# Fused multi-layer transformer forward pass with split float32r matmuls

A Trainium2 kernel in Tile, and a series of changes to it. Each change is traced through the code, then its result is given.

The kernel keeps 256 tokens as two row tiles in `hres` and runs norms, feed-forward layers, attention mixers and cross attention over them. Weights arrive by DMA from the sync queue in pieces through a ring of `NRAW = 5` raw slots; ScalarE copies each piece to a float32r high part, VectorE subtracts to get the low part, and `NW = 4` block slots hold the pairs. `mm3` multiplies such pairs as three float32r matmuls that accumulate in one PSUM bank. While the program is traced, `Arena` hands out regions of two large SBUF tiles and `Banks` hands out eight PSUM tiles. The framework records each tile's accesses and generates the semaphores that order writes and reads between engines and DMA queues.

## The inputs

The reference program's inputs, by name, type and shape:

~~~text
x: float32 [1, 256, 1024]
ffn1_norm: float32 [1, 1024]
ffn1_w_gu: float32 [1, 1024, 5632]
ffn1_w_down: float32 [1, 2816, 1024]
mix_norm: float32 [1, 1024]
w_in: float32 [1, 1024, 5444]
b_gate: float32 [1, 2048]
q_norm_dsa: float32 [1, 64]
k_norm_dsa: float32 [1, 64]
q_norm_moba: float32 [1, 64]
k_norm_moba: float32 [1, 64]
w_branch_dsa: float32 [1, 512, 1024]
w_branch_moba: float32 [1, 512, 1024]
w_out: float32 [1, 1024, 1024]
ffn2_norm: float32 [1, 1024]
ffn2_w_gu: float32 [1, 1024, 5632]
ffn2_w_down: float32 [1, 2816, 1024]
rel_bias: float32 [32, 16]
mem_2: float32 [1, 256, 1024]
positions_2: int32 [1, 256]
norm_mix_2: float32 [2, 1024]
norm_cross_2: float32 [2, 1024]
norm_mem_2: float32 [2, 1024]
norm_mlp_2: float32 [2, 1024]
norm_final_2: float32 [1024]
mla_w_dkv_2: float32 [1, 1024, 704]
mla_g_q_2: float32 [1, 384]
mla_g_kv_2: float32 [1, 256]
mla_w_uq_2: float32 [1, 384, 1536]
mla_w_ukv_2: float32 [1, 256, 2048]
mla_w_o_2: float32 [1, 1024, 1024]
sb_w_qkv_2: float32 [1, 1024, 3072]
sb_w_o_2: float32 [1, 1024, 1024]
xa_w_q_2: float32 [2, 1024, 512]
xa_w_kv_2: float32 [2, 1024, 1024]
xa_w_o_2: float32 [2, 512, 1024]
mlp_w_in_2: float32 [2, 1024, 4096]
mlp_w_out_2: float32 [2, 4096, 1024]
~~~

## The kernel

This version passes the check below. Parts that the changes do not touch are left out, as marked.

~~~python
import math
from collections import deque
from contextlib import ExitStack
import numpy as np
import concourse.bass as bass
from concourse import mybir
FT = mybir.dt.float32
FR = mybir.dt.float32r
I32 = mybir.dt.int32
AF = mybir.ActivationFunctionType
OP = mybir.AluOpType
AX = mybir.AxisListType
EPS = 1e-6
BIG = -1e38
NEG = -1e30
GONE = -3e38
D = 1024
DFF = 2816
DMLP = 4096
NW = 4
PIECE = 1024
NRAW = 5
WARM = 50
class Arena:
    def __init__(self, tile, elems, slot):
        self.tile = tile
        self.SLOT = slot // 32
        self.n = elems // 32
        self.free_at = [0] * self.n
        self.used = [False] * self.n
        self.clock = 0
        self.live = 0
    def alloc(self, elems):
        n = -(-elems // 32)
        best = None
        for o in range(0, self.n - n + 1, self.SLOT if n >= self.SLOT else 4):
            if any(self.used[o:o + n]):
                continue
            s0 = o // self.SLOT * self.SLOT
            fresh = 0 if n >= self.SLOT else not any(self.used[s0:s0 + self.SLOT])
            key = (fresh, max(self.free_at[o:o + n]))
            if best is None or key < best[:2]:
                best = (*key, o)
        assert best is not None, f"arena is full: {n * 32} wanted, {self.live * 32} of {self.n * 32} live"
        o = best[2]
        for i in range(o, o + n):
            self.used[i] = True
        self.live += n
        return Buf(self, o, n, elems)
class Buf:
    def __init__(self, arena, o, n, elems):
        self.arena, self.o, self.n = arena, o, n
        self.ap = arena.tile[:, o * 32:o * 32 + elems]
    def v(self, pat=None, **kw):
        return self.ap if pat is None else self.ap.rearrange(pat, **kw)
    def free(self):
        a = self.arena
        a.clock += 1
        for i in range(self.o, self.o + self.n):
            a.used[i] = False
            a.free_at[i] = a.clock
        a.live -= self.n
class Banks:
    def __init__(self, tiles):
        self.tiles = tiles
        self.free_list = deque(range(len(tiles)))
    def alloc(self):
        assert self.free_list, "no PSUM bank"
        return Bank(self, self.free_list.popleft())
class Bank:
    def __init__(self, pool, i):
        self.pool, self.i = pool, i
        self.ap = pool.tiles[i]
    def free(self):
        self.pool.free_list.append(self.i)
class Block:
    pass
class Stream:
    def __init__(self, nc, raw, high, low, plan):
        self.nc, self.raw, self.high, self.low = nc, raw, high, low
        self.plan = plan
        self.pieces = [(b, o, src, shape) for b, (_, ps) in enumerate(plan) for (o, src, shape) in ps]
        self.loaded = 0
        self.split_piece = 0
        self.prepared = 0
        self.taken = 0
        self.free_slots = deque(range(NW))
        self.slots = {}
    def load(self, n):
        for _ in range(n):
            self._load()
    def start(self, n):
        for _ in range(n):
            self._prep()
    def _raw(self, j, shape):
        n = int(np.prod(shape))
        ap = self.raw[:, (j % NRAW) * PIECE:(j % NRAW) * PIECE + n]
        if len(shape) == 2:
            ap = ap.rearrange("p (a b) -> p a b", a=shape[0])
        return ap
    def _load(self):
        j = self.loaded
        if j < len(self.pieces):
            _, _, src, shape = self.pieces[j]
            self.nc.sync.dma_start(self._raw(j, shape), src)
            self.loaded += 1
    def _prep(self):
        b = self.prepared
        s = self.free_slots.popleft()
        self.slots[b] = s
        while self.split_piece < len(self.pieces) and self.pieces[self.split_piece][0] == b:
            j = self.split_piece
            _, o, _, shape = self.pieces[j]
            n = int(np.prod(shape))
            r = self._raw(j, (n,))
            h = self.high[:, s * 2048 + o:s * 2048 + o + n]
            lo = self.low[:, s * 2048 + o:s * 2048 + o + n]
            self.nc.scalar.activation(h, r, AF.Copy)
            self.nc.vector.tensor_sub(lo, r, h.bitcast(FT))
            self.split_piece += 1
            self._load()
        self.prepared += 1
    def next(self, key):
        assert self.plan[self.taken][0] == key, (self.plan[self.taken][0], key)
        b = self.taken
        self.taken += 1
        blk = Block()
        s = self.slots.pop(b)
        n = max(o + int(np.prod(sh)) for o, _, sh in self.plan[b][1])
        hi = self.high[:, s * 2048:s * 2048 + n]
        lo = self.low[:, s * 2048:s * 2048 + n]
        blk.h, blk.l = hi, lo
        def view(pat, **kw):
            return hi.rearrange(pat, **kw), lo.rearrange(pat, **kw)
        def done():
            self.free_slots.append(s)
            while self.free_slots and self.prepared < len(self.plan):
                self._prep()
        blk.view, blk.done = view, done
        return blk
def row_view(w, r0, nk, c0, n):
    ncol = w.shape[-1]
    return bass.AP(tensor=w.tensor, offset=w.offset + r0 * ncol + c0, ap=[[ncol, 128], [128 * ncol, nk], [1, n]])
def blk_rows(w, r0, nk, c0, n):
    step = max(1, PIECE // n)
    ps = []
    for k in range(0, nk, step):
        m = min(step, nk - k)
        ps.append((k * n, row_view(w, r0 + k * 128, m, c0, n), (m, n)))
    return ps
def col_blocks(key, w, c0, n, nk=8):
    return [(key, blk_rows(w, k * 128, min(4, nk - k), c0, n)) for k in range(0, nk, 4)]
def make_plan(a):
    plan = []
    def ffn(key, gu, down, n):
        gu, down = gu[0], down[0]
        def U(c):
            for k in (0, 4):
                plan.append((key + "u", [(0, row_view(gu, k * 128, 4, c * 256, 256), (4, 256)),
                                         (1024, row_view(gu, k * 128, 4, DFF + c * 256, 256), (4, 256))]))
        def Dn(c):
            plan.append((key + "d", blk_rows(down, c * 256, 2, 0, 1024)))
        for c in range(n):
            U(c)
            if c >= 2:
                Dn(c - 2)
        Dn(n - 2)
        Dn(n - 1)
    def mlp(key, wi, wo):
        for c in range(9):
            if c < 8:
                plan.extend(col_blocks(key + "u", wi, c * 512, 512))
            if c >= 1:
                for k in (0, 2):
                    plan.append((key + "d", blk_rows(wo, ((c - 1) * 4 + k) * 128, 2, 0, 1024)))
    def rows_out(key, w, nk):
        for k in range(0, nk, 2):
            plan.append((key, blk_rows(w, k * 128, 2, 0, 1024)))
    def cross(key, i):
        plan.extend(col_blocks(key + "q", a["xa_w_q_2"][i], 0, 512))
        if i:
            for c in (0, 256):
                plan.append((key + "k", blk_rows(a["xa_w_kv_2"][i], 0, 8, c, 256)))
        plan.extend(col_blocks(key + "v", a["xa_w_kv_2"][i], 512, 512))
        rows_out(key + "o", a["xa_w_o_2"][i], 4)
# ... lines 186 to 209 left out
    def uq_part(k, h0, nh, c0, n):
        return bass.AP(tensor=uq.tensor, offset=uq.offset + k * 128 * 1536 + h0 * 192 + c0,
                       ap=[[1536, 128], [192, nh], [1, n]])
# ... lines 213 to 229 left out
class Side:
    def __init__(self, width):
        self.width = width
        self.queue = deque()
        self.active = []
    def add(self, *gens):
        self.queue.extend(gens)
# ... lines 237 to 252 left out
    def drain(self):
        while self.queue or self.active:
            self.step()
def fused_kernel(ctx, tc, a, out):
    nc = tc.nc
    PE, ACT, DVE, POOL = nc.tensor, nc.scalar, nc.vector, nc.gpsimd
    ctx.enter_context(tc.manual_schedule())
    sb = ctx.enter_context(tc.tile_pool(name="sb", bufs=1))
    psp = ctx.enter_context(tc.tile_pool(name="ps", bufs=1, space=bass.MemoryType.PSUM))
    drp = ctx.enter_context(tc.tile_pool(name="dr", bufs=1, space=bass.MemoryType.DRAM))
    raw = sb.tile([128, NRAW * PIECE], FT, name="raw")
    wh = sb.tile([128, NW * 2048], FR, name="wh")
    wl = sb.tile([128, NW * 2048], FR, name="wl")
    hres = sb.tile([128, 2, D], FT, name="hres")
    gain = sb.tile([128, D], FT, name="gain")
    FRN = 12416
    FTN = 14720
    fr_tile = sb.tile([128, FRN], FR, name="fr_tile")
    ft_tile = sb.tile([128, FTN], FT, name="ft_tile")
    fr = Arena(fr_tile, FRN, 2048)
    ft = Arena(ft_tile, FTN, 1024)
    banks = Banks([psp.tile([128, 512], FT, name=f"bank{i}") for i in range(8)])
    identf = sb.tile([128, 128], FT, name="identf")
    identr = sb.tile([128, 128], FR, name="identr")
    mhalf = sb.tile([128, 8], FT, name="mhalf")
    cmask = sb.tile([128, 256], FT, name="cmask")
    tri = sb.tile([128, 128], FT, name="tri")
    mones = sb.tile([128, 128], FT, name="mones")
    smask = sb.tile([128, 128], FR, name="smask")
    hgain = sb.tile([128, 4], FT, name="hgain")
    cq = sb.tile([128, 2, 64], FT, name="cq")
    sq = sb.tile([128, 2, 64], FT, name="sq")
    ck = sb.tile([128, 2, 64], FT, name="ck")
    sk = sb.tile([128, 2, 64], FT, name="sk")
    bvec = drp.tile([16, 512], FT, name="bvec")
    bskew = drp.tile([16, 128 * 385], FT, name="bskew")
    def bcast_row(src, n, off=0):
        return bass.AP(tensor=src.tensor, offset=src.offset + off, ap=[[0, 128], [1, n]])
    W = Stream(nc, raw, wh, wl, make_plan(a))
    nc.sync.dma_start(hres[:, 0, 0:512], a["x"][0, 0:128, 0:512])
    nc.sync.dma_start(hres[:, 0, 512:1024], a["x"][0, 0:128, 512:1024])
    nc.sync.dma_start(gain, bcast_row(a["ffn1_norm"], D))
    W.load(2)
    nc.sync.dma_start(hres[:, 1, :], a["x"][0, 128:256, :])
    W.load(NRAW - 2)
    jp = ft.alloc(128)
    POOL.iota(jp.ap.bitcast(I32), pattern=[[1, 128]], base=0, channel_multiplier=-1)
    DVE.tensor_scalar(identf, jp.ap.bitcast(I32), 0.0, None, op0=OP.is_equal)
    DVE.memset(mhalf, -0.5)
    DVE.tensor_scalar(identr, jp.ap.bitcast(I32), 0.0, None, op0=OP.is_equal)
    def small_loads():
        for i, nm in enumerate(("q_norm_dsa", "k_norm_dsa", "q_norm_moba", "k_norm_moba")):
            g = a[nm]
            for s in range(2):
                POOL.dma_start(hgain[s * 64:(s + 1) * 64, i:i + 1],
                               bass.AP(tensor=g.tensor, offset=g.offset, ap=[[1, 64], [1, 1]]))
        DVE.memset(rb.ap[0:64], NEG)
        POOL.dma_start(rb.ap[0:32], a["rel_bias"])
        POOL.dma_start(oh.ap[0:33], a["onehot"])
        POOL.dma_start(pi.ap.bitcast(I32), bass.AP(tensor=a["positions_2"].tensor, offset=a["positions_2"].offset,
                                                   ap=[[1, 128], [128, 2]]))
        POOL.dma_start(fi.ap, bcast_row(a["inv_freq"], 32))
    rb, oh, pi, fi = ft.alloc(16), ft.alloc(384), ft.alloc(2), ft.alloc(32)
    def late_consts():
        DVE.memset(cmask[:, 0:128], 0.0)
        DVE.tensor_scalar(cmask[:, 128:256], jp.ap.bitcast(I32), 0.0, BIG, op0=OP.is_gt, op1=OP.mult)
        DVE.tensor_scalar(tri, jp.ap.bitcast(I32), 0.0, -1.0, op0=OP.is_le, op1=OP.mult)
        DVE.memset(mones, -1.0)
        DVE.tensor_scalar(smask, jp.ap.bitcast(I32), 0.0, NEG, op0=OP.is_le, op1=OP.mult)
        jp.free()
        for i in (0, 2):
            POOL.tensor_scalar(hgain[:, i:i + 1], hgain[:, i:i + 1], 0.125, None, op0=OP.mult)
        p = banks.alloc()
        PE.matmul(p.ap[0:16, 0:384], rb.ap[0:33], oh.ap[0:33], start=True, stop=True)
        bs = ft.alloc(384)
        ACT.activation(bs.ap[0:16], p.ap[0:16, 0:384], AF.Copy)
        p.free()
        POOL.dma_start(bvec[:, 0:384], bs.ap[0:16])
        POOL.dma_start(bass.AP(tensor=bskew.tensor, offset=bskew.offset, ap=[[128 * 385, 16], [385, 128], [1, 383]]),
                       bass.AP(tensor=bvec.tensor, offset=bvec.offset, ap=[[512, 16], [0, 128], [1, 383]]))
        rb.free()
        oh.free()
        bs.free()
        pf = ft.alloc(2)
        DVE.tensor_copy(pf.ap, pi.ap.bitcast(I32))
        c1 = 6.28125
        c2 = math.floor((2 * math.pi - c1) * 2 ** 22) / 2 ** 22
        c3 = float(np.float32(2 * math.pi - c1 - c2))
        magic = 12582912.0
        scale = 192.0 ** -0.5
        ang = ft.alloc(64)
        av = ang.v("p (t f) -> p t f", t=2)
        for t in range(2):
            DVE.tensor_scalar(av[:, t, :], fi.ap, pf.ap[:, t:t + 1], None, op0=OP.mult)
        kk, rr, tr = ft.alloc(64), ft.alloc(64), ft.alloc(64)
        for which in (0, 1):
            DVE.tensor_scalar(kk.ap, ang.ap, 1.0 / (2 * math.pi), 0.25 * which, op0=OP.mult, op1=OP.add)
            DVE.tensor_scalar(kk.ap, kk.ap, magic, None, op0=OP.add)
            DVE.tensor_scalar(kk.ap, kk.ap, magic, None, op0=OP.subtract)
            DVE.scalar_tensor_tensor(rr.ap, kk.ap, -c1, ang.ap, op0=OP.mult, op1=OP.add)
            DVE.scalar_tensor_tensor(rr.ap, kk.ap, -c2, rr.ap, op0=OP.mult, op1=OP.add)
            DVE.scalar_tensor_tensor(rr.ap, kk.ap, -c3, rr.ap, op0=OP.mult, op1=OP.add)
            if which:
                DVE.tensor_scalar(rr.ap, rr.ap, math.pi / 2, None, op0=OP.add)
            DVE.tensor_scalar(rr.ap, rr.ap, 3.1415925, -3.1415925, op0=OP.min, op1=OP.max)
            ACT.activation(tr.ap, rr.ap, AF.Sin)
            tv = tr.v("p (t f) -> p t f", t=2)
            dst = (sk, sq) if which == 0 else (ck, cq)
            sign = -1.0 if which == 0 else 1.0
            DVE.tensor_scalar(dst[0][:, :, 0:32], tv, sign, None, op0=OP.mult)
            DVE.tensor_scalar(dst[0][:, :, 32:64], tv, 1.0, None, op0=OP.mult)
            DVE.tensor_scalar(dst[1][:, :, 0:32], tv, sign * scale, None, op0=OP.mult)
            DVE.tensor_scalar(dst[1][:, :, 32:64], tv, scale, None, op0=OP.mult)
        for b in (pi, fi, pf, ang, kk, rr, tr):
            b.free()
    def load_gain(src, off=0):
        POOL.dma_start(gain, bcast_row(src, D, off))
    def mm3(o, ah, al, bh, bl, first, last):
        PE.matmul(o, ah, bh, start=first, stop=False)
        PE.matmul(o, ah, bl, start=False, stop=False)
        PE.matmul(o, al, bh, start=False, stop=last)
    class Pair:
        def __init__(self, nk):
            self.nk = nk
            self.bh, self.bl = fr.alloc(nk * 256), fr.alloc(nk * 256)
            self.h = self.bh.v("p (t k c) -> p t k c", t=2, k=nk)
            self.l = self.bl.v("p (t k c) -> p t k c", t=2, k=nk)
        def st(self, t, k):
            return self.h[:, t, k, :], self.l[:, t, k, :]
        def both(self, k):
            return self.h[:, :, k, :], self.l[:, :, k, :]
        def put(self, t, k0, nk, src):
            h, lo = self.h[:, t, k0:k0 + nk, :], self.l[:, t, k0:k0 + nk, :]
            s = src.rearrange("p (k c) -> p k c", k=nk)
            ACT.activation(h, s, AF.Copy)
            DVE.tensor_sub(lo, s, h.bitcast(FT))
        def free(self):
            self.bh.free()
            self.bl.free()
    class Norm:
        def __init__(self, t, x, dst):
            self.t, self.x, self.dst = t, x, dst
            self.ss = ft.alloc(4)
            self.xn = ft.alloc(D)
        def square(self, n):
            s = slice(n * 512, (n + 1) * 512)
            ACT.activation(self.xn.ap[:, s], self.x[:, s], AF.Square, scale=1.0 / 32,
                           accum_out=self.ss.ap[:, n:n + 1])
        def scale(self):
            s = self.ss.ap
            POOL.tensor_scalar(s[:, 2:3], s[:, 0:1], s[:, 1:2], EPS, op0=OP.add, op1=OP.add)
            POOL.tensor_tensor(s[:, 3:4], s[:, 2:3], mhalf[:, 0:1], op=OP.pow)
            for n in range(2):
                c = slice(n * 512, (n + 1) * 512)
                DVE.scalar_tensor_tensor(self.xn.ap[:, c], self.x[:, c], s[:, 3:4], gain[:, c],
                                         op0=OP.mult, op1=OP.mult)
        def tr(self):
            for n in range(2):
                p = banks.alloc()
                for j in range(4):
                    k = n * 4 + j
                    PE.transpose(p.ap[:, j * 128:(j + 1) * 128], self.xn.ap[:, k * 128:(k + 1) * 128], identf)
                self.dst.put(self.t, n * 4, 4, p.ap)
                p.free()
            self.xn.free()
            self.ss.free()
    class Boundary:
        def __init__(self, factor, next_gain, dst=None):
            self.factor, self.next_gain = factor, next_gain
            self.dst = dst
            self.norms = [None, None]
            self.release = None
        def resid(self, t, n, bank):
            s = slice(n * 512, (n + 1) * 512)
            DVE.scalar_tensor_tensor(hres[:, t, s], bank.ap, self.factor, hres[:, t, s], op0=OP.mult, op1=OP.add)
            bank.free()
        def square(self, t, n):
            if self.norms[t] is None:
                if self.dst is None:
                    self.dst = Pair(8)
                self.norms[t] = Norm(t, hres[:, t, :], self.dst)
            self.norms[t].square(n)
        def scale(self, t):
            self.norms[t].scale()
            if t == 1 and self.next_gain is not None:
                self.next_gain()
        def tr(self, t):
            self.norms[t].tr()
            if t == 1 and self.release:
                self.release()
    def final_rows(blks, lhs, t, n, bank, start, mid=None):
        m = len(blks) * 2
        for i, b in enumerate(blks):
            h, lo = b.view("p (k c) -> p k c", k=2)
            s = slice(n * 512, (n + 1) * 512)
            if mid and i == len(blks) - 1:
                mid()
            for k in range(2):
                ah, al = lhs(t, i, k)
                mm3(bank.ap, ah, al, h[:, k, s], lo[:, k, s], start and i == 0 and k == 0, i * 2 + k == m - 1)
    def finish(run, bd, release):
        for n in range(2):
            bk = run(0, n)
# ... lines 456 to 465 left out
        bd.release = release
    def chunk(key, act, n, bd=None, evac=None, nk=8, width=4, view=None, step=None, fine=False):
        pb = [banks.alloc(), banks.alloc()]
        o = [p.ap[:, 0:n] for p in pb]
        nb = nk // width
        def part(b, t, i):
            h, lo = view(b) if view else b.view("p (k c) -> p k c", k=width)
            for k in range(width):
                ah, al = act.st(t, i * width + k)
                mm3(o[t], ah, al, h[:, k], lo[:, k], i == 0 and k == 0, i == nb - 1 and k == width - 1)
                if fine and k == width // 2 - 1:
                    step()
        if bd is not None:
            bs = [W.next(key) for _ in range(nb)]
            for i, b in enumerate(bs):
                if i == nb - 1:
                    h, lo = view(b) if view else b.view("p (k c) -> p k c", k=width)
                    for k in range(width):
                        if k == (width // 2 if n == 512 else width - 1):
                            bd.tr(1)
                        ah, al = act.st(0, i * width + k)
                        mm3(o[0], ah, al, h[:, k], lo[:, k], i == 0 and k == 0, k == width - 1)
                else:
                    part(b, 0, i)
            evac(0, pb[0])
            for i, b in enumerate(bs):
                part(b, 1, i)
            evac(1, pb[1])
            for b in bs:
                b.done()
        else:
            for i in range(nb):
                b = W.next(key)
                for t in range(2):
                    part(b, t, i)
                    if i == nb - 1:
                        evac(t, pb[t])
                    if step:
                        step()
                b.done()
    def wide(act, bks, groups, blk, i, nb, width=4, step=None):
        for q, (p, half, cols) in enumerate(groups):
            for k in range(width):
                wH, wL = cols(blk, k)
                ah, al = act.both(i * width + k)
                o = p.ap[:, half * 256:(half + 1) * 256]
                PE.matmul(o, wH, ah, start=i == 0 and k == 0 and half == 0, stop=False, skip_group_check=True)
                PE.matmul(o, wH, al, start=False, stop=False, skip_group_check=True)
                PE.matmul(o, wL, ah, start=False, stop=i == nb - 1 and k == width - 1, skip_group_check=True)
            if step and q % 2:
                step()
    def hidden_parts(T, x, k0, nk):
        h = T.h[:, :, k0:k0 + nk, :].rearrange("p t k c -> p k t c")
        lo = T.l[:, :, k0:k0 + nk, :].rearrange("p t k c -> p k t c")
        v = x.ap.rearrange("p (k t c) -> p k t c", k=nk, t=2)
        ACT.activation(h, v, AF.Copy)
        DVE.tensor_sub(lo, v, h.bitcast(FT))
    def ffn(key, act, bd_in, bd_out, next_set, mid=None, beside=None, NC=11):
        acc = {}
        hT = {}
        pend = []
        def step():
            if pend:
                pend.pop(0)()
        def first():
            hid = [None, None]
            def evac(t, p):
                x = hid[t] = ft.alloc(256)
                ACT.activation(x.ap, p.ap[:, 0:256], AF.Silu)
                DVE.tensor_mul(x.ap, x.ap, p.ap[:, 256:512])
                p.free()
            def tr():
                p = banks.alloc()
                T = hT[0] = Pair(2)
                for t in range(2):
                    for k in range(2):
                        PE.transpose(p.ap[:, (t * 2 + k) * 128:(t * 2 + k + 1) * 128],
                                     hid[t].ap[:, k * 128:(k + 1) * 128], identf)
                    hid[t].free()
                ACT.activation(T.bh.ap, p.ap, AF.Copy)
                DVE.tensor_sub(T.bl.ap, p.ap, T.bh.ap.bitcast(FT))
                p.free()
            def view(b):
                return b.view("p (g k c) -> p k g c", g=2, k=4)
            chunk(key + "u", act, 512, bd=bd_in, evac=evac, view=view)
            pend.append(tr)
        def U(c):
            pg, pu = banks.alloc(), banks.alloc()
            def cols(g, j):
                s = slice(j * 128, (j + 1) * 128)
                def f(b, k):
                    h, lo = b.view("p (g k c) -> p g k c", g=2, k=4)
                    return h[:, g, k, s], lo[:, g, k, s]
                return f
            groups = [((pg, pu)[g], j, cols(g, j)) for g in range(2) for j in range(2)]
            bs = []
            for i in range(2):
                b = W.next(key + "u")
                wide(act, None, groups, b, i, 2, step=step)
                if i == 0:
                    b.done()
            x = ft.alloc(512)
            ACT.activation(x.ap, pg.ap, AF.Silu)
            DVE.tensor_mul(x.ap, x.ap, pu.ap)
            pg.free()
            pu.free()
            b.done()
            def parts():
                hT[c] = Pair(2)
                hidden_parts(hT[c], x, 0, 2)
                x.free()
            pend.append(parts)
        def down_part(c, b, t, first):
            h, lo = b.view("p (k c) -> p k c", k=2)
            for k in range(2):
                ah, al = hT[c].st(t, k)
                for n in range(2):
                    s = slice(n * 512, (n + 1) * 512)
                    mm3(acc[t, n].ap, ah, al, h[:, k, s], lo[:, k, s], first and k == 0, False)
        first()
        for t in range(2):
            for n in range(2):
                acc[t, n] = banks.alloc()
        for c in range(1, NC):
            U(c)
            if c == 4 and mid:
                mid()
            if beside and c >= 2:
                next(beside, None)
            if c >= 2:
                b = W.next(key + "d")
                down_part(c - 2, b, 0, c == 2)
                step()
                down_part(c - 2, b, 1, c == 2)
                b.done()
                hT.pop(c - 2).free()
        act.free()
        ACT.preload_act_table_set(next_set)
        bs = [W.next(key + "d"), W.next(key + "d")]
        def run(t, n, mid=None):
            final_rows(bs, lambda t, i, k: hT[NC - 2 + i].st(t, k), t, n, acc[t, n], False, mid)
            return acc[t, n]
        def release():
            for b in bs:
                b.done()
            for c in (NC - 2, NC - 1):
                hT.pop(c).free()
        finish(run, bd_out, release)
    def mlp(key, act, bd_in, bd_out):
        acc = {}
        hT = {}
        pend = []
        def step():
            if pend:
                pend.pop(0)()
        def first():
            hid = [None, None]
            def evac(t, p):
                x = hid[t] = ft.alloc(512)
                ACT.activation(x.ap, p.ap, AF.Relu)
                DVE.tensor_mul(x.ap, x.ap, x.ap)
                p.free()
            def tr(t):
                if 0 not in hT:
                    hT[0] = Pair(4)
                x = hid[t]
                p = banks.alloc()
                for k in range(4):
                    PE.transpose(p.ap[:, k * 128:(k + 1) * 128], x.ap[:, k * 128:(k + 1) * 128], identf)
                x.free()
                hT[0].put(t, 0, 4, p.ap)
                p.free()
            chunk(key + "u", act, 512, bd=bd_in, evac=evac)
            pend.extend([lambda: tr(0), lambda: tr(1)])
        def U(c):
            pb = [banks.alloc(), banks.alloc()]
            def cols(j):
                s = slice(j * 128, (j + 1) * 128)
                def f(b, k):
                    h, lo = b.view("p (k c) -> p k c", k=4)
                    return h[:, k, s], lo[:, k, s]
                return f
            groups = [(pb[j // 2], j % 2, cols(j)) for j in range(4)]
            for i in range(2):
                b = W.next(key + "u")
                wide(act, None, groups, b, i, 2, step=step)
                if i == 0:
                    b.done()
            xs = []
            for p in pb:
                x = ft.alloc(512)
                ACT.activation(x.ap, p.ap, AF.Relu)
                DVE.tensor_mul(x.ap, x.ap, x.ap)
                p.free()
                xs.append(x)
            b.done()
            def parts(j):
                if c not in hT:
                    hT[c] = Pair(4)
                hidden_parts(hT[c], xs[j], j * 2, 2)
                xs[j].free()
            pend.extend([lambda: parts(0), lambda: parts(1)])
        def down_part(c, b, i, t):
            h, lo = b.view("p (k c) -> p k c", k=2)
            for k in range(2):
                ah, al = hT[c].st(t, i * 2 + k)
                for n in range(2):
                    s = slice(n * 512, (n + 1) * 512)
                    mm3(acc[t, n].ap, ah, al, h[:, k, s], lo[:, k, s], c == 0 and i == 0 and k == 0, False)
# ... lines 675 to 688 left out
        bs = [W.next(key + "d"), W.next(key + "d")]
        def run(t, n, mid=None):
            final_rows(bs, lambda t, i, k: hT[7].st(t, i * 2 + k), t, n, acc[t, n], False, mid)
            return acc[t, n]
        def release():
            for b in bs:
                b.done()
            hT.pop(7).free()
        finish(run, bd_out, release)
    def softmax_rows(ps, add, L, nm, c0, n, col):
        DVE.tensor_tensor_reduce(out=L[:, c0:c0 + n], in0=ps[:, c0:c0 + n], in1=add, op0=OP.add, op1=OP.min,
                                 scale=-1.0, scalar=3e38, accum_out=nm[:, col:col + 1])
    def exp_rows(L, nm, c0, n, col):
        ACT.activation(L[:, c0:c0 + n], L[:, c0:c0 + n], AF.Exp, bias=nm[:, col:col + 1], scale=-1.0,
                       accum_out=nm[:, 2 + col:3 + col])
    def causal_finish(S, add0, add1, v_at, put, done_add=lambda: None):
# ... lines 705 to 720 left out
        PT = ft.alloc(384)
# ... lines 722 to 734 left out
        def __init__(self, pair, k, half=None):
            self.pair, self.k = pair, k
            self.rows = slice(0, 128) if half is None else slice(half * 64, half * 64 + 64)
        def __call__(self, o):
            h, lo = self.pair.both(self.k)
            h, lo = h[self.rows], lo[self.rows]
            s = o.ap[self.rows, 0:256].rearrange("p (t c) -> p t c", t=2)
            ACT.activation(h, s, AF.Copy)
            DVE.tensor_sub(lo, s, h.bitcast(FT))
    def mixer(act, bd_in, bd_out):
        heads, chain, norms = Side(6), Side(1), Side(4)
        def step():
            norms.step()
            heads.step()
            chain.step()
# ... lines 750 to 752 left out
        def idx_evac(t, p):
            x = idx[t] = ft.alloc(388)
            ACT.activation(x.ap[:, 0:320], p.ap[:, 0:320], AF.Copy)
            ACT.activation(x.ap[:, 320:384], p.ap[:, 256:320], AF.Copy)
            ACT.activation(x.ap[:, 384:388], p.ap[:, 320:324], AF.Copy)
            p.free()
        def indexer():
# ... lines 760 to 771 left out
            for t in range(2):
                n = 128 * (t + 1)
                acc[t] = ft.alloc(n)
                for s in range(2):
# ... lines 776 to 779 left out
                    R = ft.alloc(2 * n)
# ... lines 781 to 802 left out
            ready.add("msel")
        def qk_evac(dst, tag, col):
            def f(t, p):
                ss, y, junk = ft.alloc(16), ft.alloc(512), ft.alloc(64)
# ... lines 807 to 829 left out
            return f
        def v_evac(dst, tag):
            def f(t, p):
                ACT.activation(dst.ap[:, t * 512:(t + 1) * 512], p.ap, AF.Copy)
                p.free()
                ready.add((tag, "v", t))
            return f
        order = [("b", h) for h in range(8)] + [("a", h) for h in range(8)]
        def load_bias(i):
            if i < 16:
                w, h = order[i]
                bias[i] = ft.alloc(256)
                hb = h + (0 if w == "a" else 8)
                s = bskew[hb:hb + 1, :]
                POOL.dma_start(bias[i].ap, bass.AP(tensor=s.tensor, offset=s.offset + 127, ap=[[384, 128], [1, 256]]))
        def head(i):
# ... lines 846 to 852 left out
            S = banks.alloc()
# ... lines 854 to 857 left out
            B = bias.pop(i)
# ... lines 859 to 862 left out
        g = {}
        def gate_chunk(c, bd=None):
            w, n = c // 2, c % 2
            s = slice(n * 512, (n + 1) * 512)
            if n == 0:
                for t in range(2):
                    g[t, w] = ft.alloc(D)
            def evac(t, p):
                DVE.tensor_add(g[t, w].ap[:, s], p.ap, gain[:, s])
                p.free()
            chunk("g", act, 512, bd=bd, evac=evac, step=step)
        def sigmoid(w):
            for n in range(2):
                for t in range(2):
                    c = slice(n * 512, (n + 1) * 512)
                    ACT.activation(g[t, w].ap[:, c], g[t, w].ap[:, c], AF.Sigmoid)
# ... lines 879 to 921 left out
        def mix_tr(t, n):
            p = banks.alloc()
            for j in range(4):
                c = n * 512 + j * 128
                PE.transpose(p.ap[:, j * 128:(j + 1) * 128], g[t, 0].ap[:, c:c + 128], identf)
            mT.put(t, n * 4, 4, p.ap)
            p.free()
# ... lines 929 to 942 left out
        def after():
            count[0] += 1
            if count[0] in (2, 4):
                pend.pop(0)()
# ... lines 947 to 950 left out
        bs = [W.next("wo"), W.next("wo")]
        def part(t, o, i, b):
            h, lo = b.view("p (k c) -> p k c", k=4)
            for k in range(4):
                ah, al = mT.st(t, i * 4 + k)
                mm3(o.ap, ah, al, h[:, k], lo[:, k], i == 0 and k == 0, i == 1 and k == 3)
# ... lines 957 to 985 left out
        def release():
            bs[0].done()
            bs[1].done()
            mT.free()
        bd_out.release = release
    def rows_finish(key, oT, bd_out, step=None, nk=8):
        acc = {}
        for t in range(2):
# ... lines 994 to 1007 left out
        return acc
    def rows_last(key, oT, acc, bd_out, step=None, nk=8):
        bs = [W.next(key), W.next(key)]
        def run(t, n, mid=None):
            final_rows(bs, lambda t, i, k: oT.st(t, nk - 4 + i * 2 + k), t, n, acc[t, n], nk == 4, mid)
            return acc[t, n]
        def release():
            for b in bs:
                b.done()
            oT.free()
        finish(run, bd_out, release)
    def mla(act, bd_in, bd_out, mem):
# ... lines 1020 to 1035 left out
        def evac_a(t, p):
# ... lines 1037 to 1045 left out
            p.free()
            def tr():
                q = banks.alloc()
                for j in range(3):
                    PE.transpose(q.ap[:, j * 128:(j + 1) * 128], y.ap[:, j * 128:(j + 1) * 128], identf)
                if t == 0:
                    lat["kv"] = Pair(2)
                lat["kv"].put(t, 0, 2, q.ap[:, 0:256])
                ACT.activation(kpv[:, t, :], q.ap[:, 256:384], AF.Copy)
                q.free()
                y.free()
            pend.append(tr)
        def evac_b(t, p):
            y = ft.alloc(384)
            lat_norm(p, 384, y, 0)
            p.free()
            def tr():
                q = banks.alloc()
                for j in range(3):
                    PE.transpose(q.ap[:, j * 128:(j + 1) * 128], y.ap[:, j * 128:(j + 1) * 128], identf)
                if t == 0:
                    lat["q"] = Pair(3)
                lat["q"].put(t, 0, 3, q.ap[:, 0:384])
                q.free()
                y.free()
# ... lines 1071 to 1073 left out
        def step():
            if pend:
                pend.pop(0)()
# ... lines 1077 to 1106 left out
        def head(h):
# ... lines 1108 to 1110 left out
            S = banks.alloc()
# ... lines 1112 to 1172 left out
    mem_rstd = sb.tile([128, 4], FT, name="mem_rstd")
# ... lines 1174 to 1223 left out
    def cross(key, act, bd_in, bd_out, mem):
# ... lines 1225 to 1230 left out
        def evac_q(t, p):
            y = qn[t] = ft.alloc(512)
            ACT.activation(y.ap, p.ap, AF.Copy, scale=128.0 ** -0.5)
            p.free()
# ... lines 1235 to 1248 left out
        def head(h):
            S = banks.alloc()
# ... lines 1251 to 1268 left out
            PT = ft.alloc(512)
# ... lines 1270 to 1286 left out
        def evac_v(t, p):
            ACT.activation(vv[:, t, :, :], p.ap.rearrange("p (h c) -> p h c", h=4), AF.Copy)
            p.free()
# ... lines 1290 to 1297 left out
    def sb_mixer(act, bd_in, bd_out, mem):
# ... lines 1299 to 1329 left out
        for half in range(2):
            V = ft.alloc(1024)
            vv = V.v("p (t h c) -> p t h c", t=2, h=4)
            frees.append(V)
            def evac_v(t, p):
                ACT.activation(vv[:, t], p.ap.rearrange("p (h c) -> p h c", h=4), AF.Copy)
                p.free()
# ... lines 1337 to 1340 left out
            for j in range(2):
                T = {}
                for w in ("sq", "sk"):
# ... lines 1344 to 1352 left out
                    T[w] = ft.alloc(512)
                    ACT.activation(T[w].ap, p.ap, AF.Copy, scale=128.0 ** -0.5 if w == "sq" else 1.0)
                    p.free()
                    b.done()
                left = [2]
                def last(T=T, left=left):
                    left[0] -= 1
                    if not left[0]:
                        T["sq"].free()
                        T["sk"].free()
# ... lines 1363 to 1368 left out
        side.add(mem_prep(1, mem))
        acc = rows_finish("so", oT, bd_out, side.step)
        side.drain()
        for b in frees:
            b.free()
        rows_last("so", oT, acc, bd_out)
    class Last(Boundary):
        def tr(self, t):
            n = self.norms[t]
            if t == 1:
                self.release()
            for c in range(2):
                s = slice(c * 512, (c + 1) * 512)
                nc.sync.dma_start(out[0, t * 128:(t + 1) * 128, s], n.xn.ap[:, s])
            n.xn.free()
            n.ss.free()
        def square(self, t, n):
            if self.norms[t] is None:
                self.norms[t] = Norm(t, hres[:, t, :], None)
            self.norms[t].square(n)
    def gains(src, i=0):
        return lambda: load_gain(src, i * D)
    b0 = Boundary(1.0, gains(a["mix_norm"]))
    warm = banks.alloc()
    for _ in range(WARM):
        PE.transpose(warm.ap[:, 0:128], identf, identf)
    warm.free()
    for t in range(2):
        for n in range(2):
            b0.square(t, n)
        b0.scale(t)
        if t == 0:
            b0.tr(0)
        W.start(1)
    b1 = Boundary(0.5, gains(a["b_gate"], 1))
    small_loads()
    ffn("f1", b0.dst, b0, b1, "sigmoid_and_others", mid=late_consts)
    b2 = Boundary(1.0, gains(a["norm_mix_2"]))
    mixer(b1.dst, b1, b2)
    b3 = Boundary(0.5, gains(a["norm_cross_2"]))
    mem = Memory()
    ffn("f2", b2.dst, b2, b3, "natural_log_exp_and_others", beside=mem_prep(0, mem))
    b4 = Boundary(1.0, gains(a["norm_mlp_2"]))
    mla(b3.dst, b3, b4, mem)
    b5 = Boundary(1.0, gains(a["norm_mix_2"], 1))
    cross("x0", b4.dst, b4, b5, mem)
    b6 = Boundary(1.0, gains(a["norm_cross_2"], 1))
    mlp("m0", b5.dst, b5, b6)
    b7 = Boundary(1.0, gains(a["norm_mlp_2"], 1))
    sb_mixer(b6.dst, b6, b7, mem)
    b8 = Boundary(1.0, gains(a["norm_final_2"]))
    cross("x1", b7.dst, b7, b8, mem)
    b9 = Last(1.0, None)
    mlp("m1", b8.dst, b8, b9)
    b9.tr(1)
_INS = ['x', 'ffn1_norm', 'ffn1_w_gu', 'ffn1_w_down', 'mix_norm', 'w_in', 'b_gate', 'q_norm_dsa', 'k_norm_dsa',
        'q_norm_moba', 'k_norm_moba', 'w_branch_dsa', 'w_branch_moba', 'w_out', 'ffn2_norm', 'ffn2_w_gu',
# ... lines 1426 to 1428 left out
def constants():
    inv = (10000.0 ** (-np.arange(0, 64, 2, dtype=np.float64) / 64)).astype(np.float32)[None, :]
    hot = np.zeros((33, 384), np.float32)
    for j in range(383):
        d = 255 - j
        if d < 0:
            b = 32
        elif d < 16:
            b = d
        else:
            b = min(31, 16 + int(math.log(d / 16) / math.log(8.0) * 16))
        hot[b, j] = 1.0
    hot[32, 383] = 1.0
    return {"inv_freq": inv, "onehot": hot}
def build(arrays):
    import concourse.bacc as bacc
    import concourse.tile as tile
    nc = bacc.Bacc("TRN2", target_bir_lowering=False, num_devices=1)
    a = {k[3:]: nc.dram_tensor(k, v.shape, mybir.dt.from_np(v.dtype), kind="ExternalInput").ap()
         for k, v in arrays.items()}
    out = nc.dram_tensor("out_0", (1, 256, D), FT, kind="ExternalOutput").ap()
# ... lines 1450 to 1453 left out
def kernel(**inputs):
    from concourse.bass_utils import run_bass_kernel_spmd
    arrays = {"in_" + k: np.ascontiguousarray(inputs[k]) for k in _INS}
    arrays.update({"in_" + k: v for k, v in constants().items()})
    nc = build(arrays)
    r = run_bass_kernel_spmd(nc, [arrays], core_ids=[0])
    return r.results[0]["out_0"]
~~~

## The check

Each version is built for the chip and then run in the instruction-level simulator with its race detector on. The run must end, and the outputs must be finite and agree with the reference within bounds. A version can fail by a data race (a PSUM bank conflict among them), a semaphore race, a deadlock, NaN or inf, wrong values, a read of memory that it has not written, or a refusal by the build. The simulator fills memory that was never written with NaN and refuses most reads of bytes that still belong to an earlier tile. Tile gives a tile its slot at its first write; tiles of one tag take their slots in the order in which the code first writes them, while other ready work may be reordered; a deadlock over slots is found when the kernel is built.

## Change 1, to the kernel above

This one passes the check and is taken as given; a later change starts from it.

~~~diff
--- before.py
+++ after.py
@@ -104,22 +104,26 @@
             _, _, src, shape = self.pieces[j]
             self.nc.sync.dma_start(self._raw(j, shape), src)
             self.loaded += 1
+    def piece(self, engine=None):
+        j = self.split_piece
+        b, o, _, shape = self.pieces[j]
+        if b not in self.slots:
+            self.slots[b] = self.free_slots.popleft()
+        s = self.slots[b]
+        n = int(np.prod(shape))
+        r = self._raw(j, (n,))
+        h = self.high[:, s * 2048 + o:s * 2048 + o + n]
+        lo = self.low[:, s * 2048 + o:s * 2048 + o + n]
+        self.nc.scalar.activation(h, r, AF.Copy)
+        (engine or self.nc.vector).tensor_sub(lo, r, h.bitcast(FT))
+        self.split_piece += 1
+        self._load()
+        if self.split_piece == len(self.pieces) or self.pieces[self.split_piece][0] != b:
+            self.prepared += 1
     def _prep(self):
         b = self.prepared
-        s = self.free_slots.popleft()
-        self.slots[b] = s
-        while self.split_piece < len(self.pieces) and self.pieces[self.split_piece][0] == b:
-            j = self.split_piece
-            _, o, _, shape = self.pieces[j]
-            n = int(np.prod(shape))
-            r = self._raw(j, (n,))
-            h = self.high[:, s * 2048 + o:s * 2048 + o + n]
-            lo = self.low[:, s * 2048 + o:s * 2048 + o + n]
-            self.nc.scalar.activation(h, r, AF.Copy)
-            self.nc.vector.tensor_sub(lo, r, h.bitcast(FT))
-            self.split_piece += 1
-            self._load()
-        self.prepared += 1
+        while self.prepared == b:
+            self.piece()
     def next(self, key):
         assert self.plan[self.taken][0] == key, (self.plan[self.taken][0], key)
         b = self.taken
~~~

## Change 2, on top of change 1

~~~diff
--- before.py
+++ after.py
@@ -20,7 +20,8 @@
 NW = 4
 PIECE = 1024
 NRAW = 5
-WARM = 50
+WARM = 14
+WARM2 = 14
 class Arena:
     def __init__(self, tile, elems, slot):
         self.tile = tile
@@ -89,9 +90,6 @@
     def load(self, n):
         for _ in range(n):
             self._load()
-    def start(self, n):
-        for _ in range(n):
-            self._prep()
     def _raw(self, j, shape):
         n = int(np.prod(shape))
         ap = self.raw[:, (j % NRAW) * PIECE:(j % NRAW) * PIECE + n]
@@ -295,7 +293,9 @@
     W = Stream(nc, raw, wh, wl, make_plan(a))
     nc.sync.dma_start(hres[:, 0, 0:512], a["x"][0, 0:128, 0:512])
     nc.sync.dma_start(hres[:, 0, 512:1024], a["x"][0, 0:128, 512:1024])
-    nc.sync.dma_start(gain, bcast_row(a["ffn1_norm"], D))
+    grow = ft.alloc(D)
+    nc.sync.dma_start(grow.ap[0:1], bass.AP(tensor=a["ffn1_norm"].tensor, offset=a["ffn1_norm"].offset,
+                                            ap=[[D, 1], [1, D]]))
     W.load(2)
     nc.sync.dma_start(hres[:, 1, :], a["x"][0, 128:256, :])
     W.load(NRAW - 2)
@@ -305,6 +305,7 @@
     DVE.memset(mhalf, -0.5)
     DVE.tensor_scalar(identr, jp.ap.bitcast(I32), 0.0, None, op0=OP.is_equal)
     def small_loads():
+        load_gain(a["mix_norm"])
         for i, nm in enumerate(("q_norm_dsa", "k_norm_dsa", "q_norm_moba", "k_norm_moba")):
             g = a[nm]
             for s in range(2):
@@ -402,13 +403,13 @@
             s = slice(n * 512, (n + 1) * 512)
             ACT.activation(self.xn.ap[:, s], self.x[:, s], AF.Square, scale=1.0 / 32,
                            accum_out=self.ss.ap[:, n:n + 1])
-        def scale(self):
+        def scale(self, gains=(gain[:, 0:512], gain[:, 512:1024])):
             s = self.ss.ap
             POOL.tensor_scalar(s[:, 2:3], s[:, 0:1], s[:, 1:2], EPS, op0=OP.add, op1=OP.add)
             POOL.tensor_tensor(s[:, 3:4], s[:, 2:3], mhalf[:, 0:1], op=OP.pow)
             for n in range(2):
                 c = slice(n * 512, (n + 1) * 512)
-                DVE.scalar_tensor_tensor(self.xn.ap[:, c], self.x[:, c], s[:, 3:4], gain[:, c],
+                DVE.scalar_tensor_tensor(self.xn.ap[:, c], self.x[:, c], s[:, 3:4], gains[n],
                                          op0=OP.mult, op1=OP.mult)
         def tr(self):
             for n in range(2):
@@ -524,7 +525,7 @@
         v = x.ap.rearrange("p (k t c) -> p k t c", k=nk, t=2)
         ACT.activation(h, v, AF.Copy)
         DVE.tensor_sub(lo, v, h.bitcast(FT))
-    def ffn(key, act, bd_in, bd_out, next_set, mid=None, beside=None, NC=11):
+    def ffn(key, act, bd_in, bd_out, next_set, mid=None, beside=None, begin=None, NC=11):
         acc = {}
         hT = {}
         pend = []
@@ -551,7 +552,10 @@
                 p.free()
             def view(b):
                 return b.view("p (g k c) -> p k g c", g=2, k=4)
-            chunk(key + "u", act, 512, bd=bd_in, evac=evac, view=view)
+            if bd_in is None:
+                opening(key + "u", act, evac)
+            else:
+                chunk(key + "u", act, 512, bd=bd_in, evac=evac, view=view)
             pend.append(tr)
         def U(c):
             pg, pu = banks.alloc(), banks.alloc()
@@ -587,6 +591,8 @@
                     s = slice(n * 512, (n + 1) * 512)
                     mm3(acc[t, n].ap, ah, al, h[:, k, s], lo[:, k, s], first and k == 0, False)
         first()
+        if begin:
+            begin()
         for t in range(2):
             for n in range(2):
                 acc[t, n] = banks.alloc()
@@ -1392,21 +1398,81 @@
             self.norms[t].square(n)
     def gains(src, i=0):
         return lambda: load_gain(src, i * D)
-    b0 = Boundary(1.0, gains(a["mix_norm"]))
-    warm = banks.alloc()
-    for _ in range(WARM):
-        PE.transpose(warm.ap[:, 0:128], identf, identf)
-    warm.free()
-    for t in range(2):
-        for n in range(2):
-            b0.square(t, n)
-        b0.scale(t)
-        if t == 0:
-            b0.tr(0)
-        W.start(1)
+    act0 = Pair(8)
+    norms = [Norm(t, hres[:, t, :], act0) for t in range(2)]
+    ones = ft.alloc(128)
+    DVE.memset(ones.ap[0:1], 1.0)
+    pg = [banks.alloc(), banks.alloc()]
+    def warm(n):
+        for _ in range(n):
+            PE.transpose(w.ap[:, 0:128], identf, identf)
+    w = banks.alloc()
+    warm(WARM)
+    for n in range(2):
+        PE.matmul(pg[n].ap, ones.ap[0:1], grow.ap[0:1, n * 512:(n + 1) * 512], start=True, stop=True)
+    warm(WARM2)
+    w.free()
+    ones.free()
+    grow.free()
+    def norm_half(t, n):
+        p = banks.alloc()
+        for j in range(4):
+            k = n * 4 + j
+            PE.transpose(p.ap[:, j * 128:(j + 1) * 128], norms[t].xn.ap[:, k * 128:(k + 1) * 128], identf)
+        act0.put(t, n * 4, 4, p.ap)
+        p.free()
+    def opening(key, act, evac):
+        gains = [p.ap for p in pg]
+        norms[0].square(0)
+        norms[0].square(1)
+        norms[0].scale(gains)
+        W.piece()
+        norm_half(0, 0)
+        W.piece(POOL)
+        norm_half(0, 1)
+        norms[1].square(0)
+        norms[1].square(1)
+        norms[1].scale(gains)
+        W.piece()
+        W.piece()
+        bs = [W.next(key), W.next(key)]
+        pb = [banks.alloc(), banks.alloc()]
+        def part(t, i, g):
+            h, lo = bs[i].view("p (g k c) -> p g k c", g=2, k=4)
+            ks = range(4)
+            o = pb[t].ap[:, g * 256:(g + 1) * 256]
+            ab = [act.st(t, i * 4 + k) for k in ks]
+            for k in ks:
+                PE.matmul(o, ab[k][0], h[:, g, k], start=i == 0 and g == 0 and k == 0, stop=False,
+                          skip_group_check=True)
+            for k in ks:
+                PE.matmul(o, ab[k][1], h[:, g, k], start=False, stop=False, skip_group_check=True)
+            for k in ks:
+                PE.matmul(o, ab[k][0], lo[:, g, k], start=False, stop=i == 1 and k == 3, skip_group_check=True)
+        for i in range(2):
+            for g in range(2):
+                part(0, i, g)
+        norm_half(1, 0)
+        norm_half(1, 1)
+        W.piece()
+        W.piece()
+        evac(0, pb[0])
+        for i in range(2):
+            for g in range(2):
+                part(1, i, g)
+            if i == 0:
+                W.piece()
+                W.piece()
+        evac(1, pb[1])
+        for n in norms:
+            n.xn.free()
+            n.ss.free()
+        for p in pg:
+            p.free()
+        for b in bs:
+            b.done()
     b1 = Boundary(0.5, gains(a["b_gate"], 1))
-    small_loads()
-    ffn("f1", b0.dst, b0, b1, "sigmoid_and_others", mid=late_consts)
+    ffn("f1", act0, None, b1, "sigmoid_and_others", mid=late_consts, begin=small_loads)
     b2 = Boundary(1.0, gains(a["norm_mix_2"]))
     mixer(b1.dst, b1, b2)
     b3 = Boundary(0.5, gains(a["norm_cross_2"]))
~~~

The change rebuilds the start: `ffn1_norm` arrives as one row and is spread by matmul into banks `pg`, and `opening` interleaves norms, weight pieces and the first matmuls. Two things are to be checked: whether the `pg` banks hold the gain on all partitions until `norms[1].scale` has read them, and whether one `start` per bank in `part` makes both column halves of `pb[t]` accumulate correctly.

`grow` receives one row on partition 0, and `ones.ap[0:1]` holds 128 values of 1.0. Each `PE.matmul(pg[n].ap, ones.ap[0:1], ...)` contracts over that one partition, so all 128 output partitions get 512 gains. `pg` pops banks 0 and 1 and `w` pops 2; `norm_half` takes 3 and 4, `pb` 5 and 6, the second norm 7 and 2. Banks 0 and 1 return only at the end of `opening`, so both `scale(gains)` calls read intact gains. `b1.scale` reads `gain`, which `small_loads` fills with `mix_norm` through `begin`.

In `part`, `start` is true for i = 0, g = 0, k = 0 alone. The Trainium skill's page "PSUM — Partial Sum Buffer" says that this clears the written bits of the whole bank over the quadrants written. The first matmul at g = 1 therefore overwrites columns 256:512, and later ones add.

Four `W.piece` calls finish blocks 0 and 1 before `W.next`; four more fill the remaining two slots, so `popleft` never meets an empty queue.

Verdict: it passes the check.

Result: the version passed the check.

## Change 3, on top of change 2

~~~diff
--- before.py
+++ after.py
@@ -20,8 +20,7 @@
 NW = 4
 PIECE = 1024
 NRAW = 5
-WARM = 14
-WARM2 = 14
+WARM = 23
 class Arena:
     def __init__(self, tile, elems, slot):
         self.tile = tile
@@ -293,10 +292,10 @@
     W = Stream(nc, raw, wh, wl, make_plan(a))
     nc.sync.dma_start(hres[:, 0, 0:512], a["x"][0, 0:128, 0:512])
     nc.sync.dma_start(hres[:, 0, 512:1024], a["x"][0, 0:128, 512:1024])
-    grow = ft.alloc(D)
-    nc.sync.dma_start(grow.ap[0:1], bass.AP(tensor=a["ffn1_norm"].tensor, offset=a["ffn1_norm"].offset,
-                                            ap=[[D, 1], [1, D]]))
-    W.load(2)
+    ACT.preload_act_table_set("silu_and_others")
+    for n in range(2):
+        nc.sync.dma_start(gain[:, n * 512:(n + 1) * 512], bcast_row(a["ffn1_norm"], 512, n * 512))
+        W.load(1)
     nc.sync.dma_start(hres[:, 1, :], a["x"][0, 128:256, :])
     W.load(NRAW - 2)
     jp = ft.alloc(128)
@@ -305,7 +304,6 @@
     DVE.memset(mhalf, -0.5)
     DVE.tensor_scalar(identr, jp.ap.bitcast(I32), 0.0, None, op0=OP.is_equal)
     def small_loads():
-        load_gain(a["mix_norm"])
         for i, nm in enumerate(("q_norm_dsa", "k_norm_dsa", "q_norm_moba", "k_norm_moba")):
             g = a[nm]
             for s in range(2):
@@ -319,6 +317,7 @@
         POOL.dma_start(fi.ap, bcast_row(a["inv_freq"], 32))
     rb, oh, pi, fi = ft.alloc(16), ft.alloc(384), ft.alloc(2), ft.alloc(32)
     def late_consts():
+        load_gain(a["mix_norm"])
         DVE.memset(cmask[:, 0:128], 0.0)
         DVE.tensor_scalar(cmask[:, 128:256], jp.ap.bitcast(I32), 0.0, BIG, op0=OP.is_gt, op1=OP.mult)
         DVE.tensor_scalar(tri, jp.ap.bitcast(I32), 0.0, -1.0, op0=OP.is_le, op1=OP.mult)
@@ -403,13 +402,16 @@
             s = slice(n * 512, (n + 1) * 512)
             ACT.activation(self.xn.ap[:, s], self.x[:, s], AF.Square, scale=1.0 / 32,
                            accum_out=self.ss.ap[:, n:n + 1])
-        def scale(self, gains=(gain[:, 0:512], gain[:, 512:1024])):
+        def rstd(self):
             s = self.ss.ap
             POOL.tensor_scalar(s[:, 2:3], s[:, 0:1], s[:, 1:2], EPS, op0=OP.add, op1=OP.add)
             POOL.tensor_tensor(s[:, 3:4], s[:, 2:3], mhalf[:, 0:1], op=OP.pow)
+            return s[:, 3:4]
+        def scale(self):
+            r = self.rstd()
             for n in range(2):
                 c = slice(n * 512, (n + 1) * 512)
-                DVE.scalar_tensor_tensor(self.xn.ap[:, c], self.x[:, c], s[:, 3:4], gains[n],
+                DVE.scalar_tensor_tensor(self.xn.ap[:, c], self.x[:, c], r, gain[:, c],
                                          op0=OP.mult, op1=OP.mult)
         def tr(self):
             for n in range(2):
@@ -1400,20 +1402,10 @@
         return lambda: load_gain(src, i * D)
     act0 = Pair(8)
     norms = [Norm(t, hres[:, t, :], act0) for t in range(2)]
-    ones = ft.alloc(128)
-    DVE.memset(ones.ap[0:1], 1.0)
-    pg = [banks.alloc(), banks.alloc()]
-    def warm(n):
-        for _ in range(n):
-            PE.transpose(w.ap[:, 0:128], identf, identf)
-    w = banks.alloc()
-    warm(WARM)
-    for n in range(2):
-        PE.matmul(pg[n].ap, ones.ap[0:1], grow.ap[0:1, n * 512:(n + 1) * 512], start=True, stop=True)
-    warm(WARM2)
-    w.free()
-    ones.free()
-    grow.free()
+    p = banks.alloc()
+    for _ in range(WARM):
+        PE.transpose(p.ap[:, 0:128], identf, identf)
+    p.free()
     def norm_half(t, n):
         p = banks.alloc()
         for j in range(4):
@@ -1422,19 +1414,23 @@
         act0.put(t, n * 4, 4, p.ap)
         p.free()
     def opening(key, act, evac):
-        gains = [p.ap for p in pg]
         norms[0].square(0)
         norms[0].square(1)
-        norms[0].scale(gains)
+        norms[0].scale()
         W.piece()
         norm_half(0, 0)
-        W.piece(POOL)
         norm_half(0, 1)
+        W.piece()
         norms[1].square(0)
         norms[1].square(1)
-        norms[1].scale(gains)
+        xn, xg = norms[1].xn.ap, ft.alloc(512)
+        POOL.tensor_tensor(xg.ap, hres[:, 1, 0:512], gain[:, 0:512], op=OP.mult)
+        r = norms[1].rstd()
+        DVE.tensor_scalar(xn[:, 0:512], xg.ap, r, None, op0=OP.mult)
         W.piece()
+        DVE.scalar_tensor_tensor(xn[:, 512:D], hres[:, 1, 512:D], r, gain[:, 512:D], op0=OP.mult, op1=OP.mult)
         W.piece()
+        xg.free()
         bs = [W.next(key), W.next(key)]
         pb = [banks.alloc(), banks.alloc()]
         def part(t, i, g):
@@ -1446,14 +1442,15 @@
                 PE.matmul(o, ab[k][0], h[:, g, k], start=i == 0 and g == 0 and k == 0, stop=False,
                           skip_group_check=True)
             for k in ks:
-                PE.matmul(o, ab[k][1], h[:, g, k], start=False, stop=False, skip_group_check=True)
+                PE.matmul(o, ab[k][0], lo[:, g, k], start=False, stop=False, skip_group_check=True)
             for k in ks:
-                PE.matmul(o, ab[k][0], lo[:, g, k], start=False, stop=i == 1 and k == 3, skip_group_check=True)
+                PE.matmul(o, ab[k][1], h[:, g, k], start=False, stop=i == 1 and k == 3, skip_group_check=True)
         for i in range(2):
             for g in range(2):
                 part(0, i, g)
-        norm_half(1, 0)
-        norm_half(1, 1)
+                if i == 1 and g == 0:
+                    norm_half(1, 0)
+                    norm_half(1, 1)
         W.piece()
         W.piece()
         evac(0, pb[0])
@@ -1467,8 +1464,6 @@
         for n in norms:
             n.xn.free()
             n.ss.free()
-        for p in pg:
-            p.free()
         for b in bs:
             b.done()
     b1 = Boundary(0.5, gains(a["b_gate"], 1))
~~~

The change loads `ffn1_norm` straight into `gain` by halves, moves the `mix_norm` load to `late_consts`, splits `rstd` from `scale`, reorders `opening`, and warms with 23 transposes. Two things are to be checked: whether `gain` holds the right vector at each read, from `opening` to `b1.scale`, and whether `xg` and `r` are complete on POOL before DVE reads them and `xg`'s space is reused.

Two DMAs write `gain[:, n * 512:(n + 1) * 512]` from `bcast_row(a["ffn1_norm"], 512, n * 512)`, whose first step of 0 repeats the row on 128 partitions; 2 × 512 columns cover the tile. `opening` reads them in `norms[0].scale()`, in `POOL.tensor_tensor(xg.ap, ...)` and in the `scalar_tensor_tensor` on columns 512:D. The next write, `load_gain(a["mix_norm"])`, is traced in `late_consts` at `c == 4`, after `first()`, and the tracked read-then-write dependency holds that DMA behind those reads. `b1` is passed to `finish` after the loop over c, so its scale reads `mix_norm`.

POOL writes `xg`, then `rstd` writes `s[:, 2:3]` and `s[:, 3:4]`. `DVE.tensor_scalar(xn[:, 0:512], xg.ap, r, ...)` reads both results, so generated semaphores make DVE wait for POOL. `xg.free()` only marks 16 granules reusable. About 3,232 of the 14,720 elements are live by then, so `alloc` finds room. A later owner of those granules writes bytes of `ft_tile` that DVE has read, and the same tracking puts that write after the read.

Verdict: it passes the check.

Result: the version passed the check.

## Change 4, on top of change 2

~~~diff
--- before.py
+++ after.py
@@ -20,8 +20,7 @@
 NW = 4
 PIECE = 1024
 NRAW = 5
-WARM = 14
-WARM2 = 14
+WARM = 50
 class Arena:
     def __init__(self, tile, elems, slot):
         self.tile = tile
@@ -293,10 +292,10 @@
     W = Stream(nc, raw, wh, wl, make_plan(a))
     nc.sync.dma_start(hres[:, 0, 0:512], a["x"][0, 0:128, 0:512])
     nc.sync.dma_start(hres[:, 0, 512:1024], a["x"][0, 0:128, 512:1024])
-    grow = ft.alloc(D)
-    nc.sync.dma_start(grow.ap[0:1], bass.AP(tensor=a["ffn1_norm"].tensor, offset=a["ffn1_norm"].offset,
-                                            ap=[[D, 1], [1, D]]))
-    W.load(2)
+    ACT.preload_act_table_set("silu_and_others")
+    for n in range(2):
+        nc.sync.dma_start(gain[:, n * 512:(n + 1) * 512], bcast_row(a["ffn1_norm"], 512, n * 512))
+        W.load(1)
     nc.sync.dma_start(hres[:, 1, :], a["x"][0, 128:256, :])
     W.load(NRAW - 2)
     jp = ft.alloc(128)
@@ -305,7 +304,6 @@
     DVE.memset(mhalf, -0.5)
     DVE.tensor_scalar(identr, jp.ap.bitcast(I32), 0.0, None, op0=OP.is_equal)
     def small_loads():
-        load_gain(a["mix_norm"])
         for i, nm in enumerate(("q_norm_dsa", "k_norm_dsa", "q_norm_moba", "k_norm_moba")):
             g = a[nm]
             for s in range(2):
@@ -319,6 +317,7 @@
         POOL.dma_start(fi.ap, bcast_row(a["inv_freq"], 32))
     rb, oh, pi, fi = ft.alloc(16), ft.alloc(384), ft.alloc(2), ft.alloc(32)
     def late_consts():
+        load_gain(a["mix_norm"])
         DVE.memset(cmask[:, 0:128], 0.0)
         DVE.tensor_scalar(cmask[:, 128:256], jp.ap.bitcast(I32), 0.0, BIG, op0=OP.is_gt, op1=OP.mult)
         DVE.tensor_scalar(tri, jp.ap.bitcast(I32), 0.0, -1.0, op0=OP.is_le, op1=OP.mult)
@@ -403,13 +402,16 @@
             s = slice(n * 512, (n + 1) * 512)
             ACT.activation(self.xn.ap[:, s], self.x[:, s], AF.Square, scale=1.0 / 32,
                            accum_out=self.ss.ap[:, n:n + 1])
-        def scale(self, gains=(gain[:, 0:512], gain[:, 512:1024])):
+        def rstd(self):
             s = self.ss.ap
             POOL.tensor_scalar(s[:, 2:3], s[:, 0:1], s[:, 1:2], EPS, op0=OP.add, op1=OP.add)
             POOL.tensor_tensor(s[:, 3:4], s[:, 2:3], mhalf[:, 0:1], op=OP.pow)
+            return s[:, 3:4]
+        def scale(self):
+            r = self.rstd()
             for n in range(2):
                 c = slice(n * 512, (n + 1) * 512)
-                DVE.scalar_tensor_tensor(self.xn.ap[:, c], self.x[:, c], s[:, 3:4], gains[n],
+                DVE.scalar_tensor_tensor(self.xn.ap[:, c], self.x[:, c], r, gain[:, c],
                                          op0=OP.mult, op1=OP.mult)
         def tr(self):
             for n in range(2):
@@ -1400,20 +1402,10 @@
         return lambda: load_gain(src, i * D)
     act0 = Pair(8)
     norms = [Norm(t, hres[:, t, :], act0) for t in range(2)]
-    ones = ft.alloc(128)
-    DVE.memset(ones.ap[0:1], 1.0)
-    pg = [banks.alloc(), banks.alloc()]
-    def warm(n):
-        for _ in range(n):
-            PE.transpose(w.ap[:, 0:128], identf, identf)
-    w = banks.alloc()
-    warm(WARM)
-    for n in range(2):
-        PE.matmul(pg[n].ap, ones.ap[0:1], grow.ap[0:1, n * 512:(n + 1) * 512], start=True, stop=True)
-    warm(WARM2)
-    w.free()
-    ones.free()
-    grow.free()
+    p = banks.alloc()
+    for _ in range(WARM):
+        PE.transpose(p.ap[:, 0:128], identf, identf)
+    p.free()
     def norm_half(t, n):
         p = banks.alloc()
         for j in range(4):
@@ -1422,19 +1414,23 @@
         act0.put(t, n * 4, 4, p.ap)
         p.free()
     def opening(key, act, evac):
-        gains = [p.ap for p in pg]
         norms[0].square(0)
         norms[0].square(1)
-        norms[0].scale(gains)
+        norms[0].scale()
         W.piece()
         norm_half(0, 0)
-        W.piece(POOL)
         norm_half(0, 1)
+        W.piece()
         norms[1].square(0)
         norms[1].square(1)
-        norms[1].scale(gains)
+        xn, xg = norms[1].xn.ap, ft.alloc(512)
+        POOL.tensor_tensor(xg.ap, hres[:, 1, 0:512], gain[:, 0:512], op=OP.mult)
+        r = norms[1].rstd()
+        DVE.tensor_scalar(xn[:, 0:512], xg.ap, r, None, op0=OP.mult)
         W.piece()
+        DVE.scalar_tensor_tensor(xn[:, 512:D], hres[:, 1, 512:D], r, gain[:, 512:D], op0=OP.mult, op1=OP.mult)
         W.piece()
+        xg.free()
         bs = [W.next(key), W.next(key)]
         pb = [banks.alloc(), banks.alloc()]
         def part(t, i, g):
@@ -1446,14 +1442,15 @@
                 PE.matmul(o, ab[k][0], h[:, g, k], start=i == 0 and g == 0 and k == 0, stop=False,
                           skip_group_check=True)
             for k in ks:
-                PE.matmul(o, ab[k][1], h[:, g, k], start=False, stop=False, skip_group_check=True)
+                PE.matmul(o, ab[k][0], lo[:, g, k], start=False, stop=False, skip_group_check=True)
             for k in ks:
-                PE.matmul(o, ab[k][0], lo[:, g, k], start=False, stop=i == 1 and k == 3, skip_group_check=True)
+                PE.matmul(o, ab[k][1], h[:, g, k], start=False, stop=i == 1 and k == 3, skip_group_check=True)
         for i in range(2):
             for g in range(2):
                 part(0, i, g)
-        norm_half(1, 0)
-        norm_half(1, 1)
+                if i == 1 and g == 0:
+                    norm_half(1, 0)
+                    norm_half(1, 1)
         W.piece()
         W.piece()
         evac(0, pb[0])
@@ -1467,8 +1464,6 @@
         for n in norms:
             n.xn.free()
             n.ss.free()
-        for p in pg:
-            p.free()
         for b in bs:
             b.done()
     b1 = Boundary(0.5, gains(a["b_gate"], 1))
~~~

The change loads `gain` directly in two halves, defers the `mix_norm` load to `late_consts`, computes half of the second norm through `xg`, reorders matmuls in `opening`, and sets `WARM` to 50. Two things are to be checked: whether the `mix_norm` load overwrites `gain` only after `opening`'s last read, and whether `pb[0]` keeps its partial sums while the `norm_half` transposes run between its parts.

`opening` is traced inside `first()`, ahead of `for c in range(1, NC)`. It reads `gain` in the two instructions of `norms[0].scale()`, in the POOL product into `xg`, and last in the `scalar_tensor_tensor` on `gain[:, 512:D]`. `late_consts` is `mid`, called at c = 4, and its first line issues the `mix_norm` DMA into the same tile. The recorded accesses make that DMA wait for the DVE reads as well as the POOL read, so each of them sees `ffn1_norm`, which the two opening loads put on columns 0:512 and 512:1024.

The 50 warm transposes use bank 0, which goes to the queue's end. `norm_half` for the first norm pops 1 and 2, `pb` pops 3 and 4, and the two calls between `part(0, 1, 0)` and `part(0, 1, 1)` pop 5 and 6. The Trainium skill's page "PSUM — Partial Sum Buffer" confines clearing of written bits to the output's own bank. Bank 3 thus keeps its sums and bits, and `part(0, 1, 1)`, which has no `start`, adds to columns 256:512.

Verdict: it passes the check.

Result: the version passed the check.
